# A change to a kernel

A Trainium2 kernel in Tile. Each change is traced through the code before it is run; then its result is given, and at the end why.

## The inputs

From the reference program:

~~~python
D_MODEL = 1024
BATCH = 1
SEQ = 512
DEPTH = 2
N_HEADS = 16
HEAD_DIM = D_MODEL // N_HEADS
D_FF = ((8 * D_MODEL // 3 + 127) // 128) * 128
CONV_WIDTH = 3
Q_BLOCK = 128
N_MIXERS = 2
N_MOD = 6
RMS_EPS = 1e-6
N_SB_LAYERS = (DEPTH + 1) // 2
N_FOX_LAYERS = DEPTH // 2
kernel_name = "hybrid_stickbreak_fox_convffn"
_drawn_inputs = setup_inputs
def setup_inputs(seed: int = 0) -> dict:
    key = jax.random.key(seed)
    ks = jax.random.split(key, 20)
    f32 = jnp.float32
    d, f, h = D_MODEL, D_FF, N_HEADS
    def nrm(k, shape, s):
        return jax.random.normal(k, shape, f32) * s
    return {
        "x": nrm(ks[0], (BATCH, SEQ, d), 1.0),
        "c": nrm(ks[1], (BATCH, d), 1.0),
        "w_mod": nrm(ks[2], (DEPTH, d, N_MOD * d), 0.5 * d ** -0.5),
        "b_mod": nrm(ks[3], (DEPTH, N_MOD * d), 0.02),
        "g_mix_pre": 1.0 + nrm(ks[4], (DEPTH, d), 0.05),
        "g_mix_post": 1.0 + nrm(ks[5], (DEPTH, d), 0.05),
        "w_qkv": nrm(ks[6], (DEPTH, d, 3 * d), d ** -0.5),
        "w_o": nrm(ks[7], (DEPTH, d, d), d ** -0.5),
        "w_fg": nrm(ks[8], (N_FOX_LAYERS, d, h), d ** -0.5),
        "b_fg": 3.0 + nrm(ks[9], (N_FOX_LAYERS, h), 0.5),
        "g_ffn_pre": 1.0 + nrm(ks[10], (DEPTH, d), 0.05),
        "g_ffn_post": 1.0 + nrm(ks[11], (DEPTH, d), 0.05),
        "w_ffn_gate": nrm(ks[12], (DEPTH, d, f), d ** -0.5),
        "w_ffn_up": nrm(ks[13], (DEPTH, d, f), d ** -0.5),
        "w_conv": nrm(ks[14], (DEPTH, CONV_WIDTH, f), CONV_WIDTH ** -0.5),
        "b_conv": nrm(ks[15], (DEPTH, f), 0.02),
        "w_ffn_down": nrm(ks[16], (DEPTH, f, d), f ** -0.5),
    }
def setup_inputs(seed=0):
    import zlib
    import numpy as np
    out = dict(_drawn_inputs(seed))
    spreads = {}
    factors = {'g_ffn_post': 2.927, 'b_conv': 7.668}
    for name, (base, spread) in spreads.items():
        noise = np.random.default_rng([zlib.crc32(name.encode()), seed]).standard_normal(out[name].shape)
        drawn = base * np.exp(spread * noise) if base else spread * noise
        out[name] = __import__('jax').numpy.asarray(drawn.astype(out[name].dtype))
    for name, factor in factors.items():
        out[name] = (out[name] * factor).astype(out[name].dtype)
    return out
~~~

## The kernel

This version passes the check below.

~~~python
from contextlib import ExitStack
import concourse.bass as bass
import concourse.tile as tile
from concourse import mybir
from concourse.masks import make_identity
from concourse._compat import with_exitstack
F32 = mybir.dt.float32
F32R = mybir.dt.float32r
BF16 = mybir.dt.bfloat16
AF = mybir.ActivationFunctionType
ALU = mybir.AluOpType
AX = mybir.AxisListType
P = 128
D = 1024
S = 512
NT = S // P
ND = D // P
NH = 16
HD = 64
NPAIR = NH // 2
F = 2816
NF = F // P
DEPTH = 2
EPS = 1e-6
BIG = 1e30
MULN = 256
NS = 44
RES = 4
UNITS = [[10, 10, 10, 11, 10, 9, 10, 11, 9, 10, 10, 12, 8, 10, 4, 9, 6],
         [18, 12, 12, 12, 12, 12, 13, 12, 12, 12, 11, 9, 10, 10, 4, 9, 5]]
SH_A, SC_A, GT_A, SH_F, SC_F, GT_F = range(6)
@with_exitstack
def trunk(ctx, tc, x, c, w_mod, b_mod, g_mix_pre, g_mix_post, w_qkv, w_o, w_fg, b_fg,
          g_ffn_pre, g_ffn_post, w_gate, w_up, w_conv, b_conv, w_down, out):
    nc = tc.nc
    cst = ctx.enter_context(tc.tile_pool(name="cst", bufs=1))
    sb = ctx.enter_context(tc.tile_pool(name="sb", bufs=1))
    pp = ctx.enter_context(tc.tile_pool(name="pp", bufs=8, space=bass.MemoryType.PSUM))
    dr = ctx.enter_context(tc.tile_pool(name="dr", bufs=1, space=bass.MemoryType.DRAM))
    serial = [0]
    def nm(s):
        serial[0] += 1
        return f"{s}_{serial[0]}"
    def bank(s="b"):
        return pp.tile([P, 512], F32, tag="bank", name=nm(s), bufs=8)
    def slot(s, dt=F32R):
        return sb.tile([P, 512], dt, tag="slot", name=nm(s), bufs=NS)
    def t2(s):
        return sb.tile([P, 512], F32, tag="t2", name=nm(s), bufs=4)
    def t4(s, dt=F32):
        return sb.tile([P, D], dt, tag="t4", name=nm(s), bufs=3)
    def tiny(s, n=1):
        return sb.tile([P, n], F32, tag=f"tiny{n}", name=nm(s), bufs=24)
    def junk(n=512):
        return sb.tile([P, n], BF16, tag=f"junk{n}", name=nm("junk"), bufs=1)
    zid = cst.tile([P, S], F32, name="zid")
    nc.vector.memset(zid, 0.0)
    idn = zid[:, S - P :]
    make_identity(nc, idn)
    onesf = cst.tile([P, P], F32, name="onesf")
    nc.vector.memset(onesf, 1.0)
    ones = cst.tile([P, P], F32R, name="ones")
    nc.vector.tensor_copy(ones, onesf)
    mhalf = cst.tile([P, 1], F32, name="mhalf")
    nc.vector.memset(mhalf, -0.5)
    mask = cst.tile([P, P], F32, name="mask")
    nc.gpsimd.memset(mask, 0.0)
    nc.gpsimd.affine_select(mask, mask, pattern=[[-1, P]], compare_op=ALU.is_ge, fill=BIG, base=0, channel_multiplier=1)
    colA = cst.tile([P, P], F32, name="colA")
    colB = [cst.tile([P, 88], F32, name=f"colB{l}") for l in range(DEPTH)]
    xs = cst.tile([P, NT, D], F32, name="xs")
    csil = cst.tile([P, ND], F32, name="csil")
    rowsA, rowsB, rowsC = t2("rowsA"), t2("rowsB"), t2("rowsC")
    nc.sync.dma_start(rowsC[:ND, :P], c.rearrange("b (r p) -> (b r) p", p=P))
    nc.scalar.dma_start(rowsA[:96, :P], b_mod.rearrange("l (r p) -> (l r) p", p=P))
    nc.scalar.dma_start(rowsA[96:112, :P], g_mix_pre.rearrange("l (r p) -> (l r) p", p=P))
    nc.scalar.dma_start(rowsA[112:, :P], g_ffn_pre.rearrange("l (r p) -> (l r) p", p=P))
    def b_col(l, comp):
        return colA[:, 48 * l + 8 * comp : 48 * l + 8 * comp + 8]
    def g_col(l, comp):
        o = (96 if comp == SC_A else 112) + 8 * l
        return colA[:, o : o + 8]
    def mod_columns():
        ps = bank("pcol")
        nc.tensor.transpose(ps[:, :ND], rowsC[:ND, :P], idn[:ND, :ND])
        nc.scalar.activation(csil, ps[:, :ND], AF.Sigmoid)
        nc.vector.tensor_tensor(csil, csil, ps[:, :ND], op=ALU.mult)
        nc.tensor.transpose(ps[:, 128:256], rowsA[:, :P], idn)
        nc.scalar.copy(colA, ps[:, 128:256])
    def conv_rows():
        for l in range(DEPTH):
            nc.sync.dma_start(rowsB[0:66, P * l : P * l + P], w_conv[l].rearrange("k (r p) -> (k r) p", p=P))
            nc.sync.dma_start(rowsB[66:88, P * l : P * l + P], b_conv[l].rearrange("(r p) -> r p", p=P))
    def conv_columns():
        ps = bank("pcol")
        for l in range(DEPTH):
            nc.tensor.transpose(ps[:, P * l : P * l + 88], rowsB[:88, P * l : P * l + P], idn[:88, :88])
        for l in range(DEPTH):
            nc.vector.tensor_copy(colB[l], ps[:, P * l : P * l + 88])
        yield
    made = {}
    def diagonal(dst, src):
        nc.vector.tensor_tensor_reduce(junk(P), src, idn, 1.0, 0.0, op0=ALU.mult, op1=ALU.add, accum_out=dst)
    def mod_part(l, comp):
        row = comp in (GT_A, GT_F)
        acc = sb.tile([P, D], F32, tag="acc", name=nm("acc"), bufs=1)
        lo_c = comp * D
        if row:
            nc.gpsimd.memset(acc, 0.0)
            nc.sync.dma_start(acc[0:1, :], b_mod[l : l + 1, lo_c : lo_c + D])
        for d in range(ND):
            w = t4("wm")
            nc.sync.dma_start(w, w_mod[l, d * P : (d + 1) * P, lo_c : lo_c + D])
            if d == 0 and not row:
                nc.vector.tensor_scalar(acc, w, csil[:, 0:1], None, op0=ALU.mult)
            else:
                nc.vector.scalar_tensor_tensor(acc, w, csil[:, d : d + 1], acc, op0=ALU.mult, op1=ALU.add)
            yield
        ah = t4("ah", F32R)
        nc.scalar.copy(ah, acc)
        al = t4("al", F32R)
        nc.vector.tensor_tensor(al, acc, ah.bitcast(F32), op=ALU.subtract)
        if row:
            res = sb.tile([P, D], F32, tag="gt", name=nm("gt"), bufs=2)
            gp = t4("gp")
            g = (g_mix_post if comp == GT_A else g_ffn_post)[l]
            nc.sync.dma_start(gp, g.rearrange("(o n) -> o n", o=1).to_broadcast([P, D]))
        else:
            res = cst.tile([P, ND], F32, name=nm("mc"))
        yield
        for h in range(2):
            cs = slice(512 * h, 512 * h + 512)
            ps = bank("pm")
            nc.tensor.matmul(ps, ones, ah[:, cs], start=True, stop=False)
            nc.tensor.matmul(ps, ones, al[:, cs], start=False, stop=True)
            if row:
                nc.vector.tensor_tensor(res[:, cs], ps, gp[:, cs], op=ALU.mult)
            else:
                for j in range(4):
                    diagonal(res[:, 4 * h + j : 4 * h + j + 1], ps[:, j * P : (j + 1) * P])
            yield
        if not row:
            nc.vector.tensor_tensor(res, res, b_col(l, comp), op=ALU.add)
            if comp in (SC_A, SC_F):
                nc.vector.scalar_tensor_tensor(res, res, 1.0, g_col(l, comp), op0=ALU.add, op1=ALU.mult)
        made[l, comp] = res
    class Background:
        def __init__(self, parts):
            self.gens = [mod_part(*p) for p in parts]
        def step(self, n=1):
            while n and self.gens:
                try:
                    next(self.gens[0])
                    n -= 1
                except StopIteration:
                    self.gens.pop(0)
        def finish(self):
            while self.gens:
                self.step()
    def split(hi, lo, src, engine=None):
        nc.scalar.copy(hi, src)
        (engine or nc.vector).tensor_tensor(lo, src, hi.bitcast(F32), op=ALU.subtract)
    def raw(src, inner):
        w = sb.tile([P, 1024], F32, tag="wf", name=nm("wf"), bufs=3)
        v = w.rearrange("p (a b) -> p a b", b=inner)
        nc.sync.dma_start(v, src)
        return w
    def w_tile(src, inner, engine=None):
        w = raw(src, inner)
        hi = sb.tile([P, 1024], F32R, tag="wh", name=nm("wh"), bufs=3)
        lo = sb.tile([P, 1024], F32R, tag="wl", name=nm("wl"), bufs=3)
        split(hi, lo, w, engine)
        return hi, lo
    def w_slots(src, inner, engine=None):
        w = raw(src, inner)
        res = []
        for h in range(2):
            hi, lo = slot("sh"), slot("sl")
            split(hi, lo, w[:, 512 * h : 512 * h + 512], engine)
            res.append((hi, lo))
        return res
    class Stream:
        def __init__(self):
            self.keys, self.fns, self.got, self.at = [], [], {}, 0
        def add(self, key, fn):
            self.keys.append(key)
            self.fns.append(fn)
        def upto(self, i):
            while self.at <= min(i, len(self.keys) - 1):
                self.got[self.keys[self.at]] = self.fns[self.at]()
                self.at += 1
        def need(self, key, ahead=2):
            i = self.keys.index(key)
            self.upto(i + ahead)
            return self.got[key]
    ws = Stream()
    for l in range(DEPTH):
        wq = w_qkv[l].rearrange("(d p) e -> p d e", p=P)
        for p in range(NPAIR):
            vs = [((l, "v", p // 2, i), wq[:, 4 * i : 4 * i + 4, 2 * D + p * P : 2 * D + p * P + 256], 256) for i in range(2) if p % 2 == 0]
            qks = [((l, "qk", p, j), wq[:, :, j * D + p * P : j * D + p * P + P], P) for j in range(2)]
            order = vs + qks if p == 0 else qks + vs
            if l == 0:
                order = ([], qks[1:], qks)[p] if p < 3 else order
            for key, src, inner in order:
                ws.add(key, lambda src=src, inner=inner: w_tile(src, inner, nc.gpsimd))
        for p in range(NPAIR):
            fn = w_tile if p < 3 else w_slots
            ws.add((l, "o", p), lambda fn=fn, l=l, p=p: fn(w_o[l, p * P : (p + 1) * P, :].unsqueeze(1), D, nc.gpsimd))
        for f in range(NF):
            for j, w in enumerate((w_gate, w_up)):
                fn = w_slots if (f, j) == (1, 1) else w_tile
                ws.add((l, "gu", f, j), lambda fn=fn, w=w, l=l, f=f: fn(
                    w[l].rearrange("(d p) e -> p d e", p=P)[:, :, f * P : (f + 1) * P], P))
        for f in range(NF):
            fn = w_tile if f < NF - RES else w_slots
            ws.add((l, "dn", f), lambda fn=fn, l=l, f=f: fn(w_down[l, f * P : (f + 1) * P, :].unsqueeze(1), D))
    def halves(w):
        if isinstance(w, tuple):
            return [(w[0][:, 512 * h : 512 * h + 512], w[1][:, 512 * h : 512 * h + 512]) for h in range(2)]
        return w
    def mm3(ps, lhs, rhs, first, last):
        (ah, al), (bh, bl) = lhs, rhs
        nc.tensor.matmul(ps, ah, bh, start=first, stop=False)
        nc.tensor.matmul(ps, ah, bl, start=False, stop=False)
        nc.tensor.matmul(ps, al, bh, start=False, stop=last)
    def rstd(parts):
        v = tiny("v")
        if len(parts) == 2:
            nc.vector.scalar_tensor_tensor(v, parts[0], EPS, parts[1], op0=ALU.add, op1=ALU.add)
        else:
            nc.vector.tensor_scalar(v, parts[0], EPS, None, op0=ALU.add)
        r = tiny("r")
        nc.gpsimd.tensor_tensor(r, v, mhalf, op=ALU.pow)
        return r
    def square(src, engine=None):
        m = tiny("m")
        if engine is nc.vector:
            nc.vector.tensor_tensor_reduce(junk(), src, src, 1.0 / 1024.0, 0.0, op0=ALU.mult, op1=ALU.add, accum_out=m)
        else:
            nc.scalar.activation(junk(), src, AF.Square, scale=1.0 / 32.0, accum_out=m)
        return m
    def new_ht():
        hi = sb.tile([P, ND, S], F32R, tag="hth", name=nm("hth"), bufs=1)
        lo = sb.tile([P, ND, S], F32R, tag="htl", name=nm("htl"), bufs=1)
        return hi, lo
    def block(ht, d, c0, c1):
        return ht[0][:, d, c0:c1], ht[1][:, d, c0:c1]
    def stats(t, engine=None):
        return rstd([square(xs[:, t, 512 * h : 512 * h + 512], engine if h else None) for h in range(2)])
    def scaled(t, r=None, out=None):
        if r is None:
            r = stats(t)
        if out is None:
            out = sb.tile([P, D], F32, tag="xn", name=nm("xn"), bufs=2)
            out = [out[:, 512 * h : 512 * h + 512] for h in range(2)]
        for h in range(2):
            nc.vector.tensor_scalar(out[h], xs[:, t, 512 * h : 512 * h + 512], r, None, op0=ALU.mult)
        return out
    def modulated(t, xn, ht, gcol, shcol):
        ts_ = slice(t * P, (t + 1) * P)
        for h in range(2):
            ps = bank("pt")
            for j in range(4):
                d = 4 * h + j
                nc.tensor.transpose(ps[:, j * P : (j + 1) * P], xn[h][:, j * P : (j + 1) * P], idn)
            hf = t2("hf")
            for j in range(4):
                d = 4 * h + j
                js = slice(j * P, (j + 1) * P)
                nc.scalar.activation(hf[:, js], ps[:, js], AF.Identity, scale=gcol[:, d : d + 1], bias=shcol[:, d : d + 1])
            hi, lo = (x_[:, 4 * h : 4 * h + 4, ts_] for x_ in ht)
            hf = hf.rearrange("p (b k) -> p b k", b=4)
            (nc.scalar.copy if h else nc.vector.tensor_copy)(hi, hf)
            nc.vector.tensor_tensor(lo, hf, hi.bitcast(F32), op=ALU.subtract)
    def postnorm(t, banks, gt):
        ms, us = [square(b) for b in banks], []
        for h in range(2):
            us.append(t2("u"))
            nc.vector.tensor_tensor(us[h], banks[h], gt[:, 512 * h : 512 * h + 512], op=ALU.mult)
        r = rstd(ms)
        for h in range(2):
            x_ = xs[:, t, 512 * h : 512 * h + 512]
            nc.vector.scalar_tensor_tensor(x_, us[h], r, x_, op0=ALU.mult, op1=ALU.add)
    def proj(l, p, j, ht, scale, res, parts=((0, S),)):
        wh, wl = ws.need((l, "qk", p, j))
        ps = bank("pqk")
        for c0, c1 in parts:
            for d in range(ND):
                ds_ = slice(d * P, (d + 1) * P)
                mm3(ps[:, c0:c1], (wh[:, ds_], wl[:, ds_]), block(ht, d, c0, c1), d == 0, d == ND - 1)
                if c1 - c0 == S or d % 2:
                    yield
        res[p, j] = queries(ps, scale) if j == 0 else keys(ps)
    A, B = slice(0, HD), slice(HD, P)
    def queries(ps, scale):
        res = slot("qa"), slot("qb")
        for x_, own, other in ((res[0], A, B), (res[1], B, A)):
            nc.scalar.activation(x_[own], ps[own], AF.Copy, scale=scale)
            nc.vector.scalar_tensor_tensor(x_[other], ps[own], scale, x_[own].bitcast(F32), op0=ALU.mult, op1=ALU.subtract)
        return res
    def keys(ps):
        res = []
        for own, other in ((A, B), (B, A)):
            hi, lo = slot("kh"), slot("kl")
            nc.gpsimd.memset(lo.bitcast(F32)[other], 0.0)
            nc.scalar.copy(hi[own], ps[own])
            nc.gpsimd.tensor_scalar(hi[other], hi[own].bitcast(F32), 1.0, 1.0, op0=ALU.mult, op1=ALU.mult)
            nc.vector.tensor_tensor(lo[own], ps[own], hi[own].bitcast(F32), op=ALU.subtract)
            res.append((hi, lo))
        return res
    def scores(l, hd, qb, q, k):
        n = (qb + 1) * P
        qs = slice(qb * P, n)
        ps = bank("ps")
        for i in range(2):
            nc.tensor.matmul(ps[:, :n], q[hd][:, qs], k[hd][i][:, :n], start=i == 0, stop=i == 1)
        return ps, n
    def stick(ps, n):
        bt, om = slot("bt", F32), slot("om", F32)
        nc.gpsimd.memset(bt[:, n - 1 : n], 0.0)
        nc.scalar.activation(bt[:, : n - 1], ps[:, : n - 1], AF.Sigmoid)
        nc.scalar.activation(ps[:, :n], ps[:, :n], AF.Sigmoid, scale=-1.0)
        nc.vector.tensor_tensor_scan(om[:, :n][:, ::-1], ps[:, :n][:, ::-1], zid[:, S - n :][:, ::-1], 0.0, op0=ALU.mult, op1=ALU.add)
        (nc.gpsimd if n > MULN else nc.vector).tensor_tensor(bt[:, : n - 1], bt[:, : n - 1], om[:, 1:n], op=ALU.mult)
        return bt
    def fox(ps, qb, cum):
        n = (qb + 1) * P
        t = slot("fx", F32)
        m, s, r = tiny("mx"), tiny("sm"), tiny("rc")
        nc.vector.tensor_tensor_reduce(
            t[:, :n].rearrange("p (b k) -> p b k", k=P), ps[:, :n].rearrange("p (b k) -> p b k", k=P), cum(qb),
            1.0, BIG, op0=ALU.add, op1=ALU.min, accum_out=m)
        nc.scalar.activation(t[:, :n], t[:, :n], AF.Exp, scale=-1.0, bias=m, accum_out=s)
        nc.vector.reciprocal(r, s)
        nc.vector.tensor_scalar(t[:, :n], t[:, :n], r, None, op0=ALU.mult)
        return t
    def transposed(probs):
        res = {}
        for kb in range(NT):
            n = (NT - kb) * P
            ps = bank("pa")
            for qb in range(NT - 1, kb - 1, -1):
                nc.tensor.transpose(ps[:, (qb - kb) * P : (qb - kb + 1) * P], probs[qb][:, kb * P : (kb + 1) * P], idn)
            if kb == 1:
                shared = slot("ah"), slot("al")
            hi, lo = (slot("ah"), slot("al")) if kb in (0, 2) else shared
            o = 384 if kb == 3 else 0
            hi, lo = hi[:, o : o + n], lo[:, o : o + n]
            split(hi, lo, ps[:, :n])
            res[kb] = (hi, lo)
            yield res
    def weighted(h, vt, at, o):
        po = bank("po")
        for kb in range(NT):
            lhs = by_head(vt[h // 4, kb])[:, h % 4, :]
            nc.tensor.matmul(po[:, kb * P :], lhs, at[kb][0], start=kb == 0, stop=False)
            nc.tensor.matmul(po[:, kb * P :], lhs, at[kb][1], start=False, stop=kb == NT - 1)
            yield
        hi, lo, f = o
        own, other = ((A, B), (B, A))[h % 2]
        nc.scalar.copy(f[own], po[other])
        nc.vector.tensor_tensor(f[own], po[own], f[own], op=ALU.add)
        if h % 2:
            split(hi, lo, f)
    def by_head(v):
        return v.rearrange("p (h e) -> p h e", h=4)
    def values(l, g, t, ht, vt):
        w = [ws.need((l, "v", g, i), 2 - i) for i in range(2)]
        ps = bank("pv")
        for d in range(ND):
            c = slice(256 * (d % 4), 256 * (d % 4) + 256)
            mm3(ps[:, :256], block(ht, d, t * P, (t + 1) * P), (w[d // 4][0][:, c], w[d // 4][1][:, c]), d == 0, d == ND - 1)
            if d % 2:
                yield
        keep_values(ps[:, :256], g, t, vt)
    def keep_values(ps, g, t, vt):
        vt[g, t] = slot("v")
        dst = by_head(vt[g, t])
        split(dst[:, :, :HD], dst[:, :, HD:], ps.rearrange("p (h e) -> p h e", h=4))
    def forget(ht):
        w = sb.tile([P, ND * NH], F32, tag="fgw", name="fgw", bufs=1)
        nc.sync.dma_start(w.rearrange("p (d h) -> p d h", h=NH), w_fg[0].rearrange("(d p) h -> p d h", p=P))
        bcol = cst.tile([NH, 1], F32, name="bfg")
        nc.sync.dma_start(bcol, b_fg[0].rearrange("(h o) -> h o", o=1))
        wp = sb.tile([P, ND, 3 * NH], F32R, tag="fgp", name="fgp", bufs=1)
        nc.vector.tensor_copy(wp[:, :, NH : 2 * NH], zid[:, : ND * NH].rearrange("p (d h) -> p d h", h=NH))
        split(wp[:, :, :NH], wp[:, :, 2 * NH :], w.rearrange("p (d h) -> p d h", h=NH))
        ps = bank("pf")
        for d in range(ND):
            for i, h_ in enumerate(block(ht, d, 0, S)):
                nc.tensor.matmul(ps[: 3 * NH, :], wp[:, d, :], h_, start=d + i == 0, stop=d + i == ND)
        f, a, e = t2("f"), t2("a"), t2("e")
        f, a, e = f[:NH, :], a[:NH, :], e[:NH, :]
        nc.scalar.copy(a, ps[2 * NH : 3 * NH, :])
        nc.vector.scalar_tensor_tensor(f, ps[:NH, :], bcol, a, op0=ALU.add, op1=ALU.add)
        nc.vector.scalar_tensor_tensor(a, f, -1.0, f, op0=ALU.mult, op1=ALU.max)
        nc.scalar.activation(e, a, AF.Exp, scale=-1.0)
        nc.scalar.activation(a, e, AF.Ln, bias=1.0)
        nc.vector.scalar_tensor_tensor(f, f, 0.0, a, op0=ALU.min, op1=ALU.subtract)
        nc.vector.tensor_tensor_scan(e, f, f, 0.0, op0=ALU.add, op1=ALU.bypass)
        cd = dr.tile([NH, 2 * S], F32, name="cumd")
        cb, eb = (x_.rearrange("p (b k) -> p b k", k=P) for x_ in (cd, e))
        nc.sync.dma_start(cb[:, 3:6], eb[:, 1:4])
        nc.sync.dma_start(cb[:, 0:3], eb[:, 2::-1])
        nc.sync.dma_start(cb[:, 6:8], eb[:, 1::-1])
        def get(h):
            b = t4("cum").rearrange("p (b k) -> p b k", k=P)
            nc.sync.dma_start(b, cd[h : h + 1, :].rearrange("o (b k) -> o b k", k=P).to_broadcast([P, 8, P]))
            for m in (b[:, 0:6:5], b[:, 6:8]):
                nc.gpsimd.tensor_tensor(m, m, mask.unsqueeze(1).to_broadcast([P, 2, P]), op=ALU.add)
            return lambda qb: (b[:, 7:8], b[:, 2:7:4], b[:, 2::-1], b[:, 2:6])[qb]
        return get
    class Filler:
        def __init__(self, gens):
            self.gens = list(gens)
        def run(self, n):
            while n > 0 and self.gens:
                try:
                    next(self.gens[0])
                    n -= 1
                except StopIteration:
                    self.gens.pop(0)
        def finish(self):
            self.run(1 << 30)
    def drain(g):
        for _ in g:
            pass
    def attention(l, qk, vt, ot, filler, units, bg):
        get = cums_of.get(l)
        late, cums = None, {}
        for h in range(NH + 1):
            p, hd = divmod(h, 2)
            done = [0, 0]
            def fill(n=1):
                done[0] += n
                u = (units[h] * min(done[0], 12) + 11) // 12 - done[1]
                done[1] += u
                filler.run(u)
            if h < NH and hd == 0:
                ot.append((slot("oh"), slot("ol"), slot("of", F32)))
            if get and h < NH:
                for i in range(h, min(h + 2, NH)):
                    if i not in cums:
                        cums[i] = get(i)
            probs, at = {}, None
            turned = transposed(late[0]) if late else None
            for qb in range(NT - 1, -1, -1):
                if h < NH:
                    ps, n = scores(l, hd, qb, qk[p, 0], qk[p, 1])
                    probs[qb] = stick(ps, n) if l % 2 == 0 else fox(ps, qb, cums[h])
                    fill()
                if turned:
                    at = next(turned)
                    fill()
            fill(2)
            if late:
                drain(turned)
                for i, _ in enumerate(weighted(late[1], vt, at, ot[late[1] // 2])):
                    if i % 2:
                        fill()
            fill(12)
            late = (probs, h)
            with tc.high_priority(offset=-100):
                bg.step(3 if h > 1 else 0)
    def begin(vt, qk):
        ht = new_ht()
        w0 = w_mod[0].rearrange("(d p) (c j e) -> p d c j e", p=P, c=6, j=ND)
        def load(j):
            res = []
            for i in range(2):
                w = t4("wm") if i else sb.tile([P, D], F32, tag="xn", name=nm("wm"), bufs=2)
                v = w.rearrange("p (d c e) -> p d c e", d=4, c=2)
                for k in range(2):
                    nc.sync.dma_start(v[:, :, k, :], w0[:, 4 * i : 4 * i + 4, (SH_A, SC_A)[k], j, :])
                res.append(v)
            return res
        def weights(j):
            w = sb.tile([P, 1024], F32, tag="wf", name=nm("wf"), bufs=3)
            rows = w_qkv[0, j * P : (j + 1) * P, :]
            nc.sync.dma_start(w[:, 0:512], rows[:, 2 * D : 2 * D + 512])
            if j:
                scores_weights(j, w)
            return w
        def scores_weights(j, w):
            rows = w_qkv[0, j * P : (j + 1) * P, :]
            nc.sync.dma_start(w[:, 512:768], rows[:, 0:256])
            nc.sync.dma_start(w[:, 768:896], rows[:, D : D + P])
        def parted(w, cs=(slice(0, 896),)):
            hi = sb.tile([P, 1024], F32R, tag="wh", name=nm("wh"), bufs=3)
            lo = sb.tile([P, 1024], F32R, tag="wl", name=nm("wl"), bufs=3)
            for c in cs:
                split(hi[:, c], lo[:, c], w[:, c], nc.gpsimd)
                yield hi, lo
        g1 = cst.tile([P, ND], F32, name="g1")
        cols = cst.tile([P, 4 * ND], F32, name="cols0")
        part, xt, acc, H = {}, {}, [], S // 2
        def gather(j, ds_):
            if 0 in ds_:
                a = slot("acc0", F32)
                part[j] = [slot("acch"), a[:, : 2 * P], a[:, 2 * P :]]
            for d in ds_:
                src = w[j][d // 4][:, d % 4].rearrange("p c e -> p (c e)")
                dst = part[j][1 + d % 2]
                if d < 2:
                    nc.vector.tensor_scalar(dst, src, csil[:, d : d + 1], None, op0=ALU.mult)
                else:
                    nc.vector.scalar_tensor_tensor(dst, src, csil[:, d : d + 1], dst, op0=ALU.mult, op1=ALU.add)
        def narrow(j):
            a, f, odd = part[j]
            nc.vector.tensor_tensor(f, f, odd, op=ALU.add)
            yield
            nc.scalar.copy(a[:, : 2 * P], f)
            yield
            nc.vector.tensor_tensor(a[:, 2 * P :], f, a[:, : 2 * P].bitcast(F32), op=ALU.subtract)
        def sums(j, d0=ND // 2):
            gather(j, range(d0, ND))
            parts = narrow(j)
            if j + 1 < ND:
                w[j + 1] = load(j + 1) if j + 1 not in w else w[j + 1]
                gather(j + 1, range(0, 1))
            for _ in range(2):
                next(parts)
            if j + 1 < ND:
                gather(j + 1, range(1, 3))
            drain(parts)
            if j + 1 < ND:
                gather(j + 1, range(3, 4))
        def total(j):
            a = part[j][0]
            part[j].append(bank("pm"))
            ps = part[j][3][:, : 2 * P]
            nc.tensor.matmul(ps, ones, a[:, : 2 * P], start=True, stop=False)
            nc.tensor.matmul(ps, ones, a[:, 2 * P :], start=False, stop=True)
        def columns(j):
            ps = part[j][3]
            m = cols[:, 4 * j : 4 * j + 4]
            for k in range(2):
                diagonal(m[:, k : k + 1], ps[:, k * P : (k + 1) * P])
            nc.vector.tensor_scalar(m[:, 2:3], m[:, 0:1], b_col(0, SH_A)[:, j : j + 1], None, op0=ALU.add)
            nc.vector.tensor_scalar(m[:, 3:4], m[:, 1:2], g1[:, j : j + 1], g_col(0, SC_A)[:, j : j + 1], op0=ALU.add, op1=ALU.mult)
        def modulate(j, h):
            hf = t2("hf")[:, :H]
            m = cols[:, 4 * j : 4 * j + 4]
            nc.scalar.activation(hf, xt[j // 2, h][:, (j % 2) * H : (j % 2 + 1) * H], AF.Identity, scale=m[:, 3:4], bias=m[:, 2:3])
            hi, lo = block(ht, j, h * H, (h + 1) * H)
            nc.scalar.copy(hi, hf)
            return lo, hf, hi
        def rest(m, engine=None):
            lo, hf, hi = m
            (engine or nc.gpsimd).tensor_tensor(lo, hf, hi.bitcast(F32), op=ALU.subtract)
        def multiply(j, i):
            hi, lo = wq[j]
            if i < NT:
                mm3(acc[i], block(ht, j, i * P, (i + 1) * P), (hi[:, :512], lo[:, :512]), j == 0, j == ND - 1)
            else:
                c = slice(512 + P * (i - NT), 512 + P * (i - NT + 1))
                mm3(acc[i], (hi[:, c], lo[:, c]), block(ht, j, 0, S), j == 0, j == ND - 1)
        def turn(t):
            h = t // 2
            for d in range(ND):
                if t % 2 == 0 and d % 2 == 0:
                    xt[d // 2, h] = bank("pt")
                o = (d % 2) * H + (t % 2) * P
                nc.tensor.transpose(xt[d // 2, h][:, o : o + P], xn[t][d // 4][:, (d % 4) * P : (d % 4 + 1) * P], idn)
        def settle(i, h):
            ps, xt[i, h] = xt[i, h], slot("xt", F32)
            nc.scalar.copy(xt[i, h], ps)
        w, wq = {0: load(0)}, {}
        mod_columns()
        for t in range(NT):
            nc.sync.dma_start(xs[:, t, :], x[0, t * P : (t + 1) * P, :])
        wraw = {0: weights(0)}
        w[1] = load(1)
        scores_weights(0, wraw[0])
        wraw[1] = weights(1)
        w[2] = load(2)
        xn = []
        gather(0, range(ND))
        parts = narrow(0)
        next(parts)
        r = stats(0)
        drain(parts)
        total(0)
        nc.vector.tensor_scalar(g1, b_col(0, SC_A), 1.0, None, op0=ALU.add)
        for t in range(NT):
            n = t + 1
            if n == NT - 1:
                r_ = stats(n, nc.vector)
            xn.append(scaled(t, r, [slot("xn", F32), slot("xn", F32)]))
            if n < NT:
                r = stats(n) if n < NT - 1 else r_
            if t == 0:
                columns(0)
            turn(t)
        m = [modulate(0, 0)]
        first = parted(wraw[0], (slice(0, 512), slice(512, 896)))
        wq[0] = next(first)
        rest(m[0], nc.vector)
        settle(0, 0)
        settle(1, 0)
        gather(1, range(0, 8))
        m.append(modulate(0, 1))
        rest(m[1], nc.vector)
        settle(0, 1)
        next(first)
        settle(2, 0)
        settle(3, 0)
        wq[1] = next(parted(wraw[1]))
        sums(1, 8)
        settle(1, 1)
        settle(2, 1)
        settle(3, 1)
        acc += [bank("pv") for _ in range(7)]
        for j in range(ND):
            n = j + 1
            order, lead = ((4, 6, 0, 1, 2, 3, 5), 2) if j == ND - 1 else (range(7), 1 if j else 4)
            for i in order[:lead]:
                multiply(j, i)
            if n == ND:
                ws.upto(0)
            if n < ND:
                total(n)
                columns(n)
                m = [modulate(n, h) for h in range(2)]
                for m_ in m:
                    rest(m_)
                if n + 1 < ND:
                    sums(n + 1)
                    wraw[n + 1] = weights(n + 1)
                    wq[n + 1] = next(parted(wraw[n + 1]))
            for i in order[lead:]:
                multiply(j, i)
        qk[0, 0] = queries(acc[4], 0.125)
        qk[0, 1] = keys(acc[6])
        ws.upto(1)
        for g in range(2):
            for t in range(NT):
                keep_values(acc[t][:, 256 * g : 256 * g + 256], g, t, vt)
        qk[1, 0] = queries(acc[5], 0.125)
        return ht
    cums_of = {}
    for l in range(DEPTH):
        bg = Background([(l, GT_A), (l, SC_F), (l, SH_F)] if l == 0 else [])
        scale = -0.125 if l % 2 else 0.125
        vt, qk = {}, {}
        if l == 0:
            with tc.manual_schedule(engines={mybir.EngineType.Activation, mybir.EngineType.DVE, mybir.EngineType.Pool}):
                ht = begin(vt, qk)
            conv_rows()
        else:
            drain(values(l, 0, 0, ht, vt))
            ready(2)
            drain(values(l, 0, 1, ht, vt))
            first = proj(l, 0, 0, ht, scale, qk, ((0, 256), (256, 512)))
            for _ in range(4):
                next(first)
            ready(3)
            drain(values(l, 0, 2, ht, vt))
            if l % 2:
                cums_of[l] = forget(ht)
            drain(values(l, 0, 3, ht, vt))
            drain(first)
            drain(proj(l, 0, 1, ht, None, qk))
        banks = {}
        def project(t, ps_):
            ts_ = slice(t * P, (t + 1) * P)
            if t not in banks:
                banks[t] = [bank("po"), bank("po")]
            for p in ps_:
                w = halves(ws.need((l, "o", p), min(2, NPAIR - 1 - p)))
                for h in range(2):
                    mm3(banks[t][h], (ot[p][0][:, ts_], ot[p][1][:, ts_]), w[h], p == 0, p == NPAIR - 1)
                    yield
        gens, ot = [], []
        for p in range(1, NPAIR):
            if (l, p) == (0, 3):
                gens.append(conv_columns())
            gens += [proj(l, p, j, ht, s, qk) for j, s in ((0, scale), (1, None)) if (p, j) not in qk]
            if p % 2 == 0 and (p // 2, 0) not in vt:
                gens += [values(l, p // 2, t, ht, vt) for t in range(NT)]
        gens += [project(t, ps_) for ps_ in (range(3), range(3, 5)) for t in range(2)] + [project(2, range(3))]
        filler = Filler(gens)
        attention(l, qk, vt, ot, filler, UNITS[l], bg)
        filler.finish()
        bg.finish()
        ht = new_ht()
        xn = {}
        def finish_o(t, ps_):
            drain(project(t, ps_))
            postnorm(t, banks[t], made[l, GT_A])
            xn[t] = scaled(t)
        def finish_h(t):
            modulated(t, xn[t], ht, made[l, SC_F], made[l, SH_F])
        finish_o(0, range(5, NPAIR))
        drain(project(3, range(3)))
        finish_o(1, range(5, NPAIR))
        drain(project(2, range(3, 5)))
        finish_h(0)
        finish_o(2, range(5, NPAIR))
        ws.need((l, "gu", 0, 0), 0)
        drain(project(3, range(3, 4)))
        finish_h(1)
        ws.need((l, "gu", 0, 1), 0)
        finish_o(3, range(4, NPAIR))
        bg = Background([(l, GT_F)] + ([(l + 1, c_) for c_ in (SC_A, SH_A, SC_F, SH_F, GT_A)] if l + 1 < DEPTH else []))
        cb = colB[l]
        ys = []
        def gate_up(f, j, ps, c0, c1, ahead=2):
            w = halves(ws.need((l, "gu", f, j), ahead))
            for d in range(ND):
                (wh, wl), ds_ = w[d // 4], slice(d % 4 * P, (d % 4 + 1) * P)
                mm3(ps[:, c0:c1], (wh[:, ds_], wl[:, ds_]), block(ht, d, c0, c1), d == 0, d == ND - 1)
        def conv_act(f, g, u):
            a = t2("cv")
            nc.scalar.activation(a, g, AF.Identity, scale=cb[:, 44 + f : 45 + f], bias=cb[:, 66 + f : 67 + f])
            nc.vector.scalar_tensor_tensor(a[:, 1:], g[:, :-1], cb[:, 22 + f : 23 + f], a[:, 1:], op0=ALU.mult, op1=ALU.add)
            nc.vector.scalar_tensor_tensor(a[:, 2:], g[:, :-2], cb[:, f : f + 1], a[:, 2:], op0=ALU.mult, op1=ALU.add)
            nc.scalar.activation(a, a, AF.Silu)
            nc.vector.tensor_tensor(a, a, u, op=ALU.mult)
            yh, yl = slot("yh"), slot("yl")
            split(yh, yl, a)
            ys.append((yh, yl))
        first = [(bank("pgu"), bank("pgu")) for _ in range(2)]
        gate_up(0, 0, first[0][0], 0, 256)
        finish_h(2)
        gate_up(0, 1, first[0][1], 0, 256)
        gate_up(1, 0, first[1][0], 0, 256, 1)
        finish_h(3)
        gate_up(1, 1, first[1][1], 0, 256, 0)
        gate_up(0, 0, first[0][0], 256, 512, 3)
        gate_up(0, 1, first[0][1], 256, 512, 3)
        conv_act(0, *first[0])
        gate_up(1, 0, first[1][0], 256, 512)
        gate_up(1, 1, first[1][1], 256, 512)
        conv_act(1, *first[1])
        for f in range(2, NF):
            g, u = bank("pgu"), bank("pgu")
            gate_up(f, 0, g, 0, 512)
            gate_up(f, 1, u, 0, 512)
            conv_act(f, g, u)
            bg.step(4)
        bg.finish()
        banks = [[bank("pd"), bank("pd")] for _ in range(NT)]
        def down(f, t, hs=range(2)):
            w = halves(ws.need((l, "dn", f)))
            ts_ = slice(t * P, (t + 1) * P)
            for h in hs:
                mm3(banks[t][h], (ys[f][0][:, ts_], ys[f][1][:, ts_]), w[h], f == 0, f == NF - 1)
        for f in range(NF - RES):
            for t in range(NT):
                down(f, t)
        last = l + 1 == DEPTH
        if not last:
            ht = new_ht()
        def finish_next(t, l=l, xn=xn, ht=ht):
            if l + 1 < DEPTH:
                modulated(t, xn[t], ht, made[l + 1, SC_A], made[l + 1, SH_A])
        for t in range(NT):
            for hs in ((0,), (1,)) if last and t == NT - 1 else (range(2),):
                for f in range(NF - RES, NF):
                    if f == NF - RES // 2 and t > 1 and not last:
                        finish_next(t - 2)
                    down(f, t, hs)
            postnorm(t, banks[t], made[l, GT_F])
            if last:
                for h in range(2):
                    nc.sync.dma_start(out[0, t * P : (t + 1) * P, 512 * h : 512 * h + 512], xs[:, t, 512 * h : 512 * h + 512])
            else:
                xn[t] = scaled(t)
        ready = finish_next
_INS = ["x", "c", "w_mod", "b_mod", "g_mix_pre", "g_mix_post", "w_qkv", "w_o", "w_fg", "b_fg",
        "g_ffn_pre", "g_ffn_post", "w_ffn_gate", "w_ffn_up", "w_conv", "b_conv", "w_ffn_down"]
_OUTS = [((1, S, D), "float32")]
def kernel(**inputs):
    import numpy as _np
    import concourse.bacc as _bacc
    import concourse.tile as _tile
    from concourse import mybir as _mybir
    from concourse.bass_utils import run_bass_kernel_spmd as _run
    nc = _bacc.Bacc("TRN2", target_bir_lowering=False, num_devices=1, dynamic_dma_scratch_size=1024)
    arrays, args = {}, []
    for name in _INS:
        a = _np.ascontiguousarray(inputs[name])
        arrays[f"in_{name}_dram"] = a
        args.append(nc.dram_tensor(f"in_{name}_dram", a.shape, _mybir.dt.from_np(a.dtype), kind="ExternalInput").ap())
    for i, (shape, dtype) in enumerate(_OUTS):
        dt = _mybir.dt.from_np(_np.dtype(dtype))
        args.append(nc.dram_tensor(f"out_{i}_dram", shape, dt, kind="ExternalOutput").ap())
    with _tile.TileContext(nc) as tc:
        with tc.manual_schedule(engines={_mybir.EngineType.PE, _mybir.EngineType.SP}):
            trunk(tc, *args)
    r = _run(nc, [arrays], core_ids=[0])
    return r.results[0]["out_0_dram"]
~~~

## The check

Each version is built for the chip and then run in the instruction-level simulator with its race detector on. The run must end, and the outputs must be finite and agree with the reference within bounds. A version can fail by a data race, a semaphore race, a deadlock, NaN or inf, wrong values, a read of memory that it has not written, or a refusal by the build. The simulator fills memory that was never written with NaN and refuses most reads of bytes that still belong to an earlier tile. Tile gives a tile its slot at its first write; tiles of one tag take their slots in the order in which the code first writes them, while other ready work may be reordered; a deadlock over slots is found when the kernel is built.

## Change 1, to the kernel above

~~~diff
--- before.py
+++ after.py
@@ -350,19 +350,16 @@
             split(hi, lo, ps[:, :n])
             res[kb] = (hi, lo)
             yield res
-    def weighted(h, vt, at, o):
+    def weighted(p, vt, ats, o):
         po = bank("po")
         for kb in range(NT):
-            lhs = by_head(vt[h // 4, kb])[:, h % 4, :]
-            nc.tensor.matmul(po[:, kb * P :], lhs, at[kb][0], start=kb == 0, stop=False)
-            nc.tensor.matmul(po[:, kb * P :], lhs, at[kb][1], start=False, stop=kb == NT - 1)
+            vs = [by_head(vt[p // 2, kb])[:, h % 4, :] for h in (2 * p, 2 * p + 1)]
+            for i, (lo_v, lo_a) in enumerate(((0, 0), (0, 1), (1, 0))):
+                for v, at, own in zip(vs, ats, (A, B)):
+                    nc.tensor.matmul(po[own, kb * P :], v[:, (A, B)[lo_v]], at[kb][lo_a],
+                                     start=kb + i == 0, stop=kb + i == NT + 1)
             yield
-        hi, lo, f = o
-        own, other = ((A, B), (B, A))[h % 2]
-        nc.scalar.copy(f[own], po[other])
-        nc.vector.tensor_tensor(f[own], po[own], f[own], op=ALU.add)
-        if h % 2:
-            split(hi, lo, f)
+        split(*o, po)
     def by_head(v):
         return v.rearrange("p (h e) -> p h e", h=4)
     def values(l, g, t, ht, vt):
@@ -428,7 +425,7 @@
             pass
     def attention(l, qk, vt, ot, filler, units, bg):
         get = cums_of.get(l)
-        late, cums = None, {}
+        late, cums, ats = None, {}, []
         for h in range(NH + 1):
             p, hd = divmod(h, 2)
             done = [0, 0]
@@ -438,7 +435,7 @@
                 done[1] += u
                 filler.run(u)
             if h < NH and hd == 0:
-                ot.append((slot("oh"), slot("ol"), slot("of", F32)))
+                ot.append((slot("oh"), slot("ol")))
             if get and h < NH:
                 for i in range(h, min(h + 2, NH)):
                     if i not in cums:
@@ -456,9 +453,11 @@
             fill(2)
             if late:
                 drain(turned)
-                for i, _ in enumerate(weighted(late[1], vt, at, ot[late[1] // 2])):
-                    if i % 2:
+                ats.append(at)
+                if len(ats) == 2:
+                    for _ in weighted(late[1] // 2, vt, ats, ot[late[1] // 2]):
                         fill()
+                    ats = []
             fill(12)
             late = (probs, h)
             with tc.high_priority(offset=-100):
~~~

### Trace

**Step 1. The hunks.**
- `weighted` takes a pair `p` and two heads' `ats`. It issues 64-column matmuls into `po[A]` and `po[B]` of one "bank" tile, three products per `kb`, then `split(*o, po)`.
- `attention` gains the list `ats`.
- `ot` entries lose `slot("of", F32)`.
- The drain site appends `at` and calls `weighted` only when both heads of a pair are present. This changes how long tiles of tag "slot" (NS = 44) live, and where `fill()` falls.

**Step 2. Operands and values of `weighted`.** `by_head(vt[p // 2, kb])[:, h % 4, :]` is [128,128], with hi in columns 0:64 and lo in 64:128, as `keep_values` writes them. The triples (0,0), (0,1), (1,0) give hi·hi, hi·lo and lo·hi; only lo·lo is lost, which is negligible. For p=0, vt group 0 supplies heads 0 and 1. For p=7, 7//2=3 supplies heads 14 and 15, with h%4 equal to 2 and 3. The indices are right. `split(*o, po)` passes hi, lo and the whole bank; ScalarE and VectorE may read PSUM, and VectorE has a single PSUM input here.

**Step 3. Do the two open groups in one bank clear each other?** `start=kb + i == 0` is true only at kb=0, i=0, once for A and once for B. The Trainium skill's PSUM page says that `first_mm` clears the bank only over the 32-partition quadrants written. A covers quadrants 0 and 1, B covers 2 and 3, so they are disjoint. The first matmul spans columns 0:512, and later ones span kb·128 onward, all with bits set. Stop falls at 3+2=5=NT+1. Different column tiles may also share a bank at the same time, so no collision follows.

**Step 4. Is a float32r output at partition 64 legal?** The stationary operand is [128,64], and the output start partition 64 selects the column tile. The same PSUM page says that float32r matmuls force col_grp=0xf, which is uncomfortable for a tile at column 64. It states no refusal, and no builder line for it is printed. It remains a secondary risk of a refusal.

**Step 5. Lifetime of `at`.** `transposed` takes `slot("ah"), slot("al")` for kb=0, a shared pair at kb=1 that kb=3 reuses, and a pair for kb=2: 6 slots per head. Before, head h's six were read by `weighted` in iteration h+1. Now an even head's six stay live until iteration h+2, while the odd head's six are written. The removed `of` gives back only one. Does program order still fit in 44 slots? The tightest place should be where the output-projection weights sit in slots: `fn = w_tile if p < 3 else w_slots`, 4 slots for each p≥3.

**Step 6. Filler position in layer 0.**
- (1,0) is already in `qk`, and vt groups 0 and 1 exist.
- Units before `project`: p=1: 8; p=2: 16; p=3: 1+16; p=4: 16+16; p=5: 16; p=6: 16+16; p=7: 16. The sum is 137.
- Cumulative `UNITS[0]`: after h=13, 140; after h=14, 144; after h=15, 153; after h=16, 159.
- The final `fill(12)` brings `done` to at least 12 in every iteration, so these totals do not depend on the changed `fill()` calls.

**Step 7. Weights resident by then.**
- Units 138–143 are `project(0, range(3))`. p=1 needs "o" with ahead 2, so o3 comes at unit 140; p=2 brings o4 at unit 142.
- Units 144–149 are project 1.
- Units 150–151 are project 0, p=3, which fetches o5. Units 152–153 are p=4, with `min(2, 7-4)=2`, which fetches o6.
- After h=15, o3..o6 are in slots: 16. Each is read again by later `project` calls, so none is released.

**Step 8. Live slots in iteration 15, old code, at `fill(2)`.** `done` is 8 after the qb loop: (72+11)//12=6 units, reaching 150. After `fill(2)`, (90+11)//12=8 units, reaching 152. Live slots are:
- probs of head 15: 4
- `at` of head 14: 6
- vt group 3: 4
- ot pairs 0..6: 14 (pair 6 is split in iteration 14)
- o3..o6: 16

The sum is 44, exactly NS. The qk slots of head 15 are finished after its qb=0 scores, and the `om` temporaries are dead. Pair 7's `oh`, `ol` and `of` have no write yet, so they hold no slot. The old code then runs `weighted` for head 14, freeing 6 and taking 1 for `of`: 39.

**Step 9. The same point in the new code.** The count is again 44 at `fill(2)`. Then `ats.append(at)` leaves `len(ats) == 1`, and no `weighted` runs. The six stay held, and iteration 15 ends at 44.

**Step 10. Iteration 16.** There are no scores. `next(turned)` for kb=0 transposes probs[3..0] of head 15. Only `probs[0]`, whose sole block is kb=0, is finished: 43. `split` then writes `ah` (44) and `al` (45). Could another holder leave first?
- probs[1..3] are needed for kb=1..3, which come later on PE.
- `at` of head 14 and vt group 3 wait for `weighted(7)`, which reads head 15's `at`.
- ot 0..6 and o3..o6 wait for `project` steps of other t, later in PE's fixed order.

None leaves. PE runs under `manual_schedule`, and first writes of a tag keep code order, so reordering on VectorE or ScalarE gives no way around. The slot for `al` waits on `weighted(7)`, which waits on `al`.

**Step 11. Remaining places.** `fill()` inside `weighted` now runs up to four times for odd heads. `min(done[0], 12)` caps it, so totals hold. Pair 7's `ot` would be written in iteration 16 before `finish_o` reads it. `po` still takes one bank per use, and fewer banks are used than before.

**Step 12. Weighing.** Arithmetic and PSUM bits hold. The slot cycle follows from printed counts on every schedule: 45 live tiles against NS = 44 in layer 0, iteration 16. The old count of exactly 44 at `fill(2)` of iteration 15 agrees with the constant. A refusal of the float32r column tile may exist, but no printed line shows it. The forecast is a deadlock over slots found when the kernel is built.

Verdict before the run: it deadlocks (chance of passing: 5 in 100).

### Result

The version deadlocked.

~~~text
DeadlockException: Deadlock detected!
Tile wh_2158_9415 (needed by I-9417, InstTensorCopy from kernel.py::161) is waiting for a slot of tag 'wh' of pool 'sb' (bufs=3); all of that tag's slots are held by wh_1917_8583, wh_1955_8694, wh_1984_8813.
Tile wf_2186_9512 (needed by I-9513, InstDMACopy from kernel.py::166) is waiting for a slot of tag 'wf' of pool 'sb' (bufs=3); all of that tag's slots are held by wf_2101_9206, wf_2157_9413, wf_2164_9449.
Tile al_2093_9148 (needed by I-9150, InstTensorTensor from kernel.py::162) is waiting for a slot of tag 'slot' of pool 'sb' (bufs=44); all of that tag's slots are held by ah_2052_9029, ah_2065_9064, ah_2078_9095, ah_2087_9134, ah_2092_9147, al_2053_9030, al_2066_9065, al_2079_9096, al_2088_9135, fx_2047_9013, oh_1410_6694, oh_1489_6966, oh_1576_7314, oh_1661_7612, oh_1748_7963, oh_1833_8261, oh_1920_8597, ol_1411_6695, ol_1490_6967, ol_1577_7315, ol_1662_7613, ol_1749_7964, ol_1834_8262, ol_1921_8598, sh_2000_8854, sh_2002_8858, sh_2006_8874, sh_2008_8878, sh_2055_9035, sh_2057_9039, sh_2073_9 [cut]
Tile pa_2097_9161 (needed by I-9162, InstMatmult from kernel.py::344) is waiting for a slot of tag 'bank' of pool 'pp' (bufs=8); all of that tag's slots are held by pa_2091_9143, pa_2094_9151, po_1981_8809, po_1982_8810, po_2010_8888, po_2011_8889, po_2089_9138, po_2090_9139.
If the tiles on a line above must be live at the same time, raise bufs= for their tag or give some of them another tag.
  line 789, in kernel: with _tile.TileContext(nc) as tc:
~~~

## Why change 1 failed

Another version passed the same check. Against the failing version (the hunks that bear on the fault; 5 others are left out):

~~~diff
--- before.py
+++ after.py
@@ -350,16 +379,19 @@
             split(hi, lo, ps[:, :n])
             res[kb] = (hi, lo)
             yield res
-    def weighted(p, vt, ats, o):
+    def weighted(h, vt, at, o):
         po = bank("po")
         for kb in range(NT):
-            vs = [by_head(vt[p // 2, kb])[:, h % 4, :] for h in (2 * p, 2 * p + 1)]
-            for i, (lo_v, lo_a) in enumerate(((0, 0), (0, 1), (1, 0))):
-                for v, at, own in zip(vs, ats, (A, B)):
-                    nc.tensor.matmul(po[own, kb * P :], v[:, (A, B)[lo_v]], at[kb][lo_a],
-                                     start=kb + i == 0, stop=kb + i == NT + 1)
+            lhs = by_head(vt[h // 4, kb])[:, h % 4, :]
+            nc.tensor.matmul(po[:, kb * P :], lhs, at[kb][0], start=kb == 0, stop=False)
+            nc.tensor.matmul(po[:, kb * P :], lhs, at[kb][1], start=False, stop=kb == NT - 1)
             yield
-        split(*o, po)
+        hi, lo, f = o
+        own, other = ((A, B), (B, A))[h % 2]
+        nc.scalar.copy(f[own], po[other])
+        nc.vector.tensor_tensor(f[own], po[own], f[own], op=ALU.add)
+        if h % 2:
+            split(hi, lo, f)
     def by_head(v):
         return v.rearrange("p (h e) -> p h e", h=4)
     def values(l, g, t, ht, vt):
@@ -425,7 +457,7 @@
             pass
     def attention(l, qk, vt, ot, filler, units, bg):
         get = cums_of.get(l)
-        late, cums, ats = None, {}, []
+        late, cums = None, {}
         for h in range(NH + 1):
             p, hd = divmod(h, 2)
             done = [0, 0]
@@ -435,7 +467,7 @@
                 done[1] += u
                 filler.run(u)
             if h < NH and hd == 0:
-                ot.append((slot("oh"), slot("ol")))
+                ot.append((slot("oh"), slot("ol"), slot("of", F32)))
             if get and h < NH:
                 for i in range(h, min(h + 2, NH)):
                     if i not in cums:
@@ -453,11 +485,9 @@
             fill(2)
             if late:
                 drain(turned)
-                ats.append(at)
-                if len(ats) == 2:
-                    for _ in weighted(late[1] // 2, vt, ats, ot[late[1] // 2]):
+                for i, _ in enumerate(weighted(late[1], vt, at, ot[late[1] // 2])):
+                    if i % 2:
                         fill()
-                    ats = []
             fill(12)
             late = (probs, h)
             with tc.high_priority(offset=-100):
~~~

Rule, from the message and the allocator: a tile cannot be written until a slot of its tag is free, and "slot" has `NS = 44`. The change makes an even head keep its six `ah`/`al` tiles until `if len(ats) == 2`. For heads 14 and 15, `weighted` therefore needs both sets. Live at once in iteration 16, counted in the order of the code, would be 6 + 6 + 4 `v` + 14 `oh`/`ol` (pairs 0 to 6) + 16 for `o3`..`o6` = 46.

The `fx` tile puts the stop in layer 1. Five `ah`, four `al`, one `fx` and 14 `oh`/`ol` are printed. The remaining 20, partly cut off, are by count likely 16 `sh`/`sl` and four `v`. `al_2093` is the 45th. PE waits for bank `pa_2097`, whose banks include `pa_2091` and `pa_2094`, which wait for these splits. `weighted` stands behind them, and `wh` and `wf` are waits for later work.

The repair restores `def weighted(h, vt, at, o)` with its per-head body, drops `ats`, and puts back `slot("of", F32)`. Head 14's six then free before head 15's are written: 6 + 4 + 14 + 16 + 3 = 43. That cures the cycle. The five hunks left out are not printed; the kernel before the change, which has these same lines and `NS = 44`, also passed.

On a chip. The build stops while the instructions are being ordered, so no program exists and nothing reaches a chip.

The trace in hindsight. The forecast was right. Steps 5, 9 and 10 decided it: six tiles held one iteration longer. False: step 10, "`al` (45)" for kb=0, and "None leaves": the message shows head 15's kb=0 pair and kb=1's `ah` already held, with only one `fx` left, because PE ran transposes ahead through the banks; the 45th is kb=1's `al`. Step 12, "in layer 0, iteration 16": the `fx` tile shows layer 1. In the order of the code layer 0 also counts 46, yet it got past, so that count alone does not decide. The totals 137, 153 and 159 recount correctly. Step 4's doubt about a float32r output at partition 64 stays open; the passing version's printed lines have no such output. Step 3 was not run.

To carry over. When a consumer is changed to wait for two producers' results, add both sets to everything else of that tag at the last pair, in every layer, and let the tensor engine run ahead as far as its banks allow.
